# A change to a kernel

A Trainium2 kernel in Tile. Each change is traced through the code before it is run; then its result is given, and at the end why.

## The inputs

From the reference program:

~~~python
D_MODEL = 1024
BATCH = 1
SEQ = 256
DEPTH = 2
GRID_W = 64
NA_HEADS = 4
NA_HEAD_DIM = 64
NA_KH = 8
NA_KW = 16
NA_QB = 16
MLA_HEADS = 4
MLA_Q_LORA = 256
MLA_KV_LORA = 128
MLA_NOPE = 64
MLA_ROPE = 32
MLA_V = 64
GQA_HEADS = 8
GQA_KV_HEADS = 2
GQA_HEAD_DIM = 64
N_BRANCHES = 3
FFN_HIDDEN = -(-8 * D_MODEL // (3 * 256)) * 256
Q_BLOCK = 128
ROPE_THETA = 10000.0
AXIAL_THETA = 10000.0
NORM_EPS = 1e-6
N_MOD = 6
kernel_name = "hybrid_na_mla_gqa_encoder"
_drawn_inputs = setup_inputs
def setup_inputs(seed: int = 0) -> dict:
    key = jax.random.key(seed)
    ks = jax.random.split(key, 24)
    f32 = jnp.float32
    def w(k, shape, fan_in):
        return jax.random.normal(k, shape, f32) * fan_in ** -0.5
    def gain(k, shape):
        return 1.0 + 0.02 * jax.random.normal(k, shape, f32)
    L, D = DEPTH, D_MODEL
    return {
        "x": jax.random.normal(ks[0], (BATCH, SEQ, D), f32),
        "c": jax.random.normal(ks[1], (BATCH, D), f32),
        "ada_w": w(ks[2], (L, D, N_MOD * D), D),
        "ada_b": 0.02 * jax.random.normal(ks[3], (L, N_MOD * D), f32),
        "norm_mix_g": gain(ks[4], (L, D)),
        "norm_ffn_g": gain(ks[5], (L, D)),
        "w_in": w(ks[6], (L, D, _in_cols()), D),
        "na_rpb": 0.1 * jax.random.normal(ks[7], (L, NA_HEADS, 2 * NA_KH - 1, 2 * NA_KW - 1), f32),
        "mla_q_norm_g": gain(ks[8], (L, MLA_Q_LORA)),
        "mla_kv_norm_g": gain(ks[9], (L, MLA_KV_LORA)),
        "mla_w_uq": w(ks[10], (L, MLA_Q_LORA, MLA_HEADS * (MLA_NOPE + MLA_ROPE)), MLA_Q_LORA),
        "mla_w_ukv": w(ks[11], (L, MLA_KV_LORA, MLA_HEADS * (MLA_NOPE + MLA_V)), MLA_KV_LORA),
        "gqa_q_norm_g": gain(ks[12], (L, GQA_HEAD_DIM)),
        "gqa_k_norm_g": gain(ks[13], (L, GQA_HEAD_DIM)),
        "w_br_na": w(ks[14], (L, NA_HEADS * NA_HEAD_DIM, D), NA_HEADS * NA_HEAD_DIM),
        "w_br_mla": w(ks[15], (L, MLA_HEADS * MLA_V, D), MLA_HEADS * MLA_V),
        "w_br_gqa": w(ks[16], (L, GQA_HEADS * GQA_HEAD_DIM, D), GQA_HEADS * GQA_HEAD_DIM),
        "w_out": w(ks[17], (L, D, D), D),
        "ffn_w_gate_up": w(ks[18], (L, D, 2 * FFN_HIDDEN), D),
        "ffn_w_down": w(ks[19], (L, FFN_HIDDEN, D), FFN_HIDDEN),
        "final_norm_g": gain(ks[20], (D,)),
    }
def setup_inputs(seed=0):
    import zlib
    import numpy as np
    out = dict(_drawn_inputs(seed))
    spreads = {}
    factors = {'norm_mix_g': 6.47,
     'norm_ffn_g': 3.02,
     'na_rpb': 4.574,
     'mla_q_norm_g': 8.0,
     'mla_kv_norm_g': 8.0,
     'gqa_q_norm_g': 8.0,
     'gqa_k_norm_g': 8.0,
     'final_norm_g': 2.969}
    for name, (base, spread) in spreads.items():
        noise = np.random.default_rng([zlib.crc32(name.encode()), seed]).standard_normal(out[name].shape)
        drawn = base * np.exp(spread * noise) if base else spread * noise
        out[name] = __import__('jax').numpy.asarray(drawn.astype(out[name].dtype))
    for name, factor in factors.items():
        out[name] = (out[name] * factor).astype(out[name].dtype)
    return out
~~~

## The kernel

This version passes the check below. Parts that the changes do not touch are left out, as marked.

~~~python
from contextlib import ExitStack
import numpy as np
import concourse.bass as bass
import concourse.tile as tile
from concourse import mybir
from concourse._compat import with_exitstack
F32 = mybir.dt.float32
F32R = mybir.dt.float32r
AF = mybir.ActivationFunctionType
ALU = mybir.AluOpType
AX = mybir.AxisListType
P = 128
L = 2
S = 256
D = 1024
NT = S // P
KC = D // P
W = 64
EPS = 1e-6
NEG = -3.0e38
FF = 2816
FFC = FF // P
LAG = 4
DC = 9
DEF = 8
DH = 10
DM = 4
SD = 2
DO = 2
DG = 4
DN = 4
@with_exitstack
def encoder_kernel(ctx: ExitStack, tc: tile.TileContext, x, consts, cols, rows, ada_b, rpb, ada_w, w_in,
                   w_uq, w_ukv, w_na, w_mla, w_gqa, w_out, w_gu, w_dn, fng, out):
    nc = tc.nc
    cpool = ctx.enter_context(tc.tile_pool(name="cpool", bufs=1))
    act = ctx.enter_context(tc.tile_pool(name="act", bufs=2))
    rawp = ctx.enter_context(tc.tile_pool(name="rawp", bufs=5))
    spl = ctx.enter_context(tc.tile_pool(name="spl", bufs=7))
    s4p = ctx.enter_context(tc.tile_pool(name="s4p", bufs=12))
    s2p = ctx.enter_context(tc.tile_pool(name="s2p", bufs=2))
    tmp = ctx.enter_context(tc.tile_pool(name="tmp", bufs=6))
    ppl = ctx.enter_context(tc.tile_pool(name="ppl", bufs=4))
    modp = ctx.enter_context(tc.tile_pool(name="modp", bufs=2))
    smp = ctx.enter_context(tc.tile_pool(name="smp", bufs=4))
    psmm = ctx.enter_context(tc.tile_pool(name="psmm", bufs=4, space=bass.MemoryType.PSUM))
    pstp = ctx.enter_context(tc.tile_pool(name="pstp", bufs=3, space=bass.MemoryType.PSUM))
    pso = ctx.enter_context(tc.tile_pool(name="pso", bufs=1, space=bass.MemoryType.PSUM))
    uid = [0]
    def nm(s):
        uid[0] += 1
        return f"{s}_{uid[0]}"
    def t4(shape, dtype=F32):
        return s4p.tile(shape, dtype, tag="s4", name=nm("s4"))
    def t2(shape, dtype=F32):
        return tmp.tile(shape, dtype, tag="tm", name=nm("tm"))
    def sm(n):
        return smp.tile([P, n], F32, tag=f"sm{n}", name=nm("sm"))
    def tpb():
        return pstp.tile([P, 512], F32, tag="tp", name=nm("tp"))
    x_sb = cpool.tile([P, NT, D], F32, name="x_sb")
    NCOL = cols.shape[1]
    cols_sb = cpool.tile([P, NCOL], F32, name="cols_sb")
    nc.sync.dma_start(cols_sb, cols)
    NCON = consts.shape[1]
    con = cpool.tile([P, NCON], F32, name="con")
    nc.sync.dma_start(con, consts)
    o = 0
    axC = con[:, o:o + 128].rearrange("p (t d) -> p t d", t=NT); o += 128
    axS = con[:, o:o + 128].rearrange("p (t d) -> p t d", t=NT); o += 128
    mlC = con[:, o:o + 64].rearrange("p (t d) -> p t d", t=NT); o += 64
    mlS = con[:, o:o + 64].rearrange("p (t d) -> p t d", t=NT); o += 64
    mask = con[:, o:o + 64]; o += 64
    ident = con[:, o:o + P]; o += P
    ones = cpool.tile([P, 1], F32, name="ones")
    nc.vector.memset(ones, 1.0)
    onesr = cpool.tile([P, P], F32R, name="onesr")
    nc.vector.tensor_copy(onesr, ones.to_broadcast([P, P]))
    nhalf = cpool.tile([P, 8], F32, name="nhalf")
    nc.vector.memset(nhalf, -0.5)
    sc = cpool.tile([P, KC], F32, name="sc")
    nc.scalar.activation(sc, cols_sb[:, 0:KC], AF.Silu)
    def colp(l, kind, j0, n):
        base = KC + l * 64 + {"b": 0, "gm": 48, "gf": 56}[kind]
        return cols_sb[:, base + j0: base + j0 + n]
    def rstd_of(ms, n):
        r = sm(n)
        nc.gpsimd.tensor_tensor(out=r, in0=ms, in1=nhalf[:, 0:n], op=ALU.pow)
        return r
    mods = {}
    def col_mod(l, m, j0, n, acc):
        if (l, m) not in mods:
            mods[(l, m)] = modp.tile([P, KC], F32, tag=f"c{m}", name=nm("cm"))
        dst = mods[(l, m)][:, j0:j0 + n]
        ps = tpb()
        pv = ps.rearrange("p (j q) -> p j q", j=4)
        for j in range(n):
            nc.tensor.transpose(pv[:, j, :], acc[:, j * P:(j + 1) * P], ident)
        red = sm(4)[:, 0:n]
        nc.vector.tensor_reduce(out=red, in_=pv[:, 0:n, :], op=ALU.add, axis=AX.X)
        bcol = colp(l, "b", m * KC + j0, n)
        if m in (1, 4):
            r2 = sm(4)[:, 0:n]
            nc.vector.tensor_tensor(out=r2, in0=red, in1=bcol, op=ALU.add)
            g = colp(l, "gm" if m == 1 else "gf", j0, n)
            nc.vector.scalar_tensor_tensor(out=dst, in0=r2, scalar=1.0, in1=g, op0=ALU.add, op1=ALU.mult)
        else:
            nc.vector.tensor_tensor(out=dst, in0=red, in1=bcol, op=ALU.add)
    def ada_acc(acc, raw, kc0, nk):
        for j in range(nk):
            kc = kc0 + j
            if kc == 0:
                nc.vector.tensor_scalar_mul(acc, raw[:, j, :], sc[:, 0:1])
            else:
                nc.vector.scalar_tensor_tensor(out=acc, in0=raw[:, j, :], scalar=sc[:, kc:kc + 1], in1=acc,
                                               op0=ALU.mult, op1=ALU.add)
    def ada_quarter_load(l, m, q, u):
        c0 = m * D + q * 256
        raw = t4([P, 4, 256])
        nc.sync.dma_start(raw, ada_w[l, u * 512:(u + 1) * 512, c0:c0 + 256].rearrange("(k p) n -> p k n", p=P))
        return raw
    def ada_quarter_dve(l, ms, q, raws):
        accs = {m: modp.tile([P, 512], F32, tag="acc", name=nm("acc"))[:, 0:256] for m in ms}
        for kc in range(KC):
            for m in ms:
                ada_acc(accs[m], raws[(m, kc // 4)][:, kc % 4:kc % 4 + 1, :], kc, 1)
        for m in ms:
            col_mod(l, m, q * 2, 2, accs[m])
    def ada_quarter_pe(l, m, q, raws):
        if (l, m) not in mods:
            mods[(l, m)] = modp.tile([P, KC], F32, tag=f"c{m}", name=nm("cm"))
        ps = tpb()
        for kc in range(KC):
            nc.tensor.matmul(ps[0:1, 0:256], sc[:, kc:kc + 1], raws[(m, kc // 4)][:, kc % 4, :], start=(kc == 0),
                             stop=(kc == KC - 1))
        row = smp.tile([1, 256], F32, tag="row", name=nm("row"), bufs=1)
        nc.scalar.copy(row, ps[0:1, 0:256])
        pc = tpb()
        for j in range(2):
            nc.tensor.matmul(pc[:, j:j + 1], row[0:1, j * P:(j + 1) * P], ones[0:1, 0:1], start=True, stop=True)
        nc.vector.tensor_tensor(out=mods[(l, m)][:, q * 2:q * 2 + 2], in0=pc[:, 0:2],
                                in1=colp(l, "b", m * KC + q * 2, 2), op=ALU.add)
    def ada_units(l, m, hf, row):
        st = {}
        def unit(u):
            def go():
                if u == 0:
                    st["acc"] = modp.tile([P, 512], F32, tag="acc", name=nm("acc"))
                raw = rawp.tile([P, 2, 512], F32, tag="raw", name=nm("raw"))
                c0 = m * D + hf * 512
                nc.sync.dma_start(raw, ada_w[l, u * 256:(u + 1) * 256, c0:c0 + 512].rearrange("(k p) n -> p k n", p=P))
                ada_acc(st["acc"], raw, 2 * u, 2)
                if u == 3:
                    fin()
            return go
        def fin():
            acc = st["acc"]
            if not row:
                later(DG, lambda: col_mod(l, m, hf * 4, 4, acc))
                return
            if hf == 0:
                mods[(l, m)] = modp.tile([P, D], F32, tag="G", name=nm("G"), bufs=1)
            bb = t2([P, 512])
            c0 = m * D + hf * 512
            nc.sync.dma_start(bb, ada_b[l, c0:c0 + 512].partition_broadcast(P))
            ah, al = t2([P, 512], F32R), t2([P, 512], F32R)
            split_to(ah, al, acc)
            def b_():
                ps = tpb()
                nc.tensor.matmul(ps, onesr, ah, start=True, stop=False)
                nc.tensor.matmul(ps, onesr, al, start=False, stop=True)
                nc.vector.tensor_tensor(out=mods[(l, m)][:, hf * 512:(hf + 1) * 512], in0=ps, in1=bb, op=ALU.add)
            later(DG, b_)
        return [unit(u) for u in range(4)]
    def act_tiles():
        return (act.tile([P, KC, S], F32R, tag="hi", name=nm("hi")),
                act.tile([P, KC, S], F32R, tag="lo", name=nm("lo")))
    def split_to(hi_ap, lo_ap, src):
        nc.scalar.copy(hi_ap, src)
        nc.vector.tensor_tensor(out=lo_ap, in0=src, in1=hi_ap.bitcast(F32), op=ALU.subtract)
    def sumsq(t, hf, ss):
        junk = t2([P, 512])
        nc.scalar.activation(junk, x_sb[:, t, hf * 512:(hf + 1) * 512], AF.Square, scale=1.0 / 32.0,
                             accum_out=ss[:, hf:hf + 1])
    def x_rstd(t, ss):
        ms = sm(1)
        nc.gpsimd.tensor_scalar(out=ms, in0=ss[:, 0:1], scalar1=ss[:, 1:2], scalar2=EPS, op0=ALU.add, op1=ALU.add)
        return rstd_of(ms, 1)
    def x_scaled(t, r, hf):
        xs = t2([P, 512])
        nc.vector.tensor_scalar_mul(xs, x_sb[:, t, hf * 512:(hf + 1) * 512], r)
        return xs
    def transposed(xs):
        ps = tpb()
        pv = ps.rearrange("p (j q) -> p j q", j=4)
        for j in range(4):
            nc.tensor.transpose(pv[:, j, :], xs[:, j * P:(j + 1) * P], ident)
        return pv
    def modulate(t, kc0, n, xT, A, B, hT):
        full = t2([P, 512])
        fv = full.rearrange("p (j q) -> p j q", j=4)
        for j in range(n + 1):
            if j < n:
                kc = kc0 + j
                nc.scalar.activation(fv[:, j, :], xT[:, j, :], AF.Identity, scale=A[:, kc:kc + 1], bias=B[:, kc:kc + 1])
            if j >= 1:
                kc = kc0 + j - 1
                split_to(hT[0][:, kc, t * P:(t + 1) * P], hT[1][:, kc, t * P:(t + 1) * P], fv[:, j - 1, :])
    def norm(t, ss, A, B, hT):
        r = x_rstd(t, ss)
        xs = [x_scaled(t, r, hf) for hf in range(2)]
        def b_():
            for hf in range(2):
                modulate(t, hf * 4, 4, transposed(xs[hf]), A, B, hT)
        later(DN, b_)
    items = []
    state = {}
    def add(srcs, nk, n, mm, post=None, pre=()):
        items.append(dict(srcs=srcs, nk=nk, n=n, mm=mm, post=post, pre=list(pre)))
        return items[-1]
    def load_split(it):
        nk, n = it["nk"], it["n"]
        raw = rawp.tile([P, 2, 512], F32, tag="raw", name=nm("raw"))
        c = 0
        for src in it["srcs"]:
            w = src.shape[1]
            nc.sync.dma_start(raw[:, 0:nk, c:c + w], src.rearrange("(k p) n -> p k n", p=P))
            c += w
        if it.get("native"):
            it["w"] = raw
            return
        hi = spl.tile([P, 2, 512], F32R, tag="whi", name=nm("whi"))
        lo = spl.tile([P, 2, 512], F32R, tag="wlo", name=nm("wlo"))
        split_to(hi[:, 0:nk, 0:n], lo[:, 0:nk, 0:n], raw[:, 0:nk, 0:n])
        it["w"] = (hi, lo)
    def group(units_src, nkc, n, lhs, post, kc0=0, pres=None):
        ps = {}
        nu = (nkc + 1) // 2
        for u in range(nu):
            nk = min(2, nkc - 2 * u)
            def mm(t, it, u=u, nk=nk):
                if u == 0:
                    ps[t] = psmm.tile([P, 512], F32, tag="mm", name=nm("mm"))
                if it.get("native"):
                    for j in range(nk):
                        kc = 2 * u + j
                        nc.tensor.matmul(ps[t][:, 0:n], state["hF"][kc // 4][:, kc % 4, t * P:(t + 1) * P],
                                         it["w"][:, j, 0:n], start=(kc == 0), stop=(kc == nkc - 1))
                    return
                hi, lo = it["w"]
                for j in range(nk):
                    kc = 2 * u + j
                    first, last = kc == 0, kc == nkc - 1
                    nc.tensor.matmul(ps[t][:, 0:n], lhs(t, 0, kc), hi[:, j, 0:n], start=first, stop=False)
                    nc.tensor.matmul(ps[t][:, 0:n], lhs(t, 0, kc), lo[:, j, 0:n], start=False, stop=False)
                    nc.tensor.matmul(ps[t][:, 0:n], lhs(t, 1, kc), hi[:, j, 0:n], start=False, stop=last)
            pf = None
            if u == nu - 1:
                pf = lambda t: post(t, ps[t])
            add(units_src(u), nk, n, mm, pf)
    def lhs_of(T, off=0):
        return lambda t, part, kc: T[part][:, off + kc, t * P:(t + 1) * P]
    def kslice(w2d, c0, n):
        return lambda u: [w2d[u * 256:(u + 1) * 256, c0:c0 + n]]
    side = {}
    flush = set()
    cur = [0]
    deferred = []
    def later(k, fn):
        deferred.append((cur[0] + k, fn))
    def run_due(now):
        due = [f for d, f in deferred if d <= now]
        deferred[:] = [(d, f) for d, f in deferred if d > now]
        for f in due:
            f()
    def at(i, fn):
        side.setdefault(i, []).append(fn)
    ssn = {}
    def new_ss(key):
        ssn[key] = {t: smp.tile([P, 2], F32, tag="ss", name=nm("ss")) for t in range(NT)}
        return ssn[key]
    def layer(l):
# ... lines 283 to 285 left out
        i0 = len(items)
        def params():
            rw = cpool.tile([P, 512], F32, tag="rw", name=nm("rw"))
            nc.sync.dma_start(rw, rows[l].partition_broadcast(P))
            st["rw"] = rw
            for nme, g0 in (("q", 384), ("k", 448)):
                gC = cpool.tile([P, NT, 64], F32, tag=f"gC{nme}", name=nm("gC"))
                gS = cpool.tile([P, NT, 64], F32, tag=f"gS{nme}", name=nm("gS"))
# ... lines 294 to 303 left out
            st["kpe"] = cpool.tile([P, NT, 32], F32, tag="kpe", name=nm("kpe"))
            st["rq"] = cpool.tile([P, NT, 8], F32, tag="rq", name=nm("rq"))
        def na_bias():
            st["bias"] = []
            for t in range(NT):
# ... lines 309 to 319 left out
        def lazy(key, shape):
            if key not in st:
                st[key] = t4(shape)
            return st[key]
        win = w_in[l]
        def post_g1(t, ps):
# ... lines 326 to 339 left out
            nc.vector.scalar_tensor_tensor(out=cn[:, 256:384], in0=c[:, 256:384], scalar=r[:, 1:2], in1=rw[:, 256:384],
                                           op0=ALU.mult, op1=ALU.mult)
            def b_():
                tpt = tpb()
                tv = tpt.rearrange("p (j q) -> p j q", j=4)
# ... lines 345 to 359 left out
        def post_ga(t, ps):
            q = t2([P, 512])
            nc.scalar.copy(q, ps)
            def b_():
                tpt = tpb()
                tv = tpt.rearrange("p (j q) -> p j q", j=4)
                for j in range(4):
                    nc.tensor.transpose(tv[:, j, :], q[:, j * P:(j + 1) * P], ident)
                nc.scalar.copy(lazy("qkT", [P, 4, S])[:, :, t * P:(t + 1) * P], tv)
            later(DEF, b_)
        def rope64(dst, tmpv, xin, C, Sg, H):
            xv = xin.rearrange("p (h d) -> p h d", h=H)
            nc.vector.tensor_tensor(out=dst.rearrange("p (h d) -> p h d", h=H), in0=xv,
                                    in1=C.unsqueeze(1).to_broadcast([P, H, 64]), op=ALU.mult)
            x5 = xin.rearrange("p (h a b i) -> p h a b i", h=H, a=2, b=2)
            t5 = tmpv.rearrange("p (h a b i) -> p h a b i", h=H, a=2, b=2)
            s4 = Sg.rearrange("p (a b i) -> p a b i", a=2, b=2)
            for b in range(2):
                nc.vector.tensor_tensor(out=t5[:, :, :, b, :], in0=x5[:, :, :, 1 - b, :],
                                        in1=s4[:, :, b, :].unsqueeze(1).to_broadcast([P, H, 2, 16]), op=ALU.mult)
            nc.vector.tensor_tensor(out=dst, in0=dst, in1=tmpv, op=ALU.add)
        def post_gc(t, ps):
# ... lines 382 to 397 left out
            def b_():
                tpt = tpb()
                tv = tpt.rearrange("p (j q) -> p j q", j=4)
                for j in range(2):
                    nc.tensor.transpose(tv[:, j, :], rt[:, 256 + j * P:256 + (j + 1) * P], ident)
                if t == 0:
                    st["kcT"] = s2p.tile([P, 2, S], F32, tag="s2", name=nm("kcT"))
                nc.scalar.copy(st["kcT"][:, :, t * P:(t + 1) * P], tv[:, 0:2, :])
            later(DEF, b_)
        def post_gd(t, ps):
            q = t2([P, 512])
            nc.scalar.copy(q, ps)
            a = t2([P, 512])
            nc.scalar.activation(a, q, AF.Square, scale=0.125)
            ssq = sm(8)
            nc.vector.tensor_reduce(out=ssq, in_=a.rearrange("p (h d) -> p h d", h=8), op=ALU.add, axis=AX.X)
            ms = sm(8)
            nc.vector.tensor_scalar_add(ms, ssq, EPS)
            r = rstd_of(ms, 8)
            nc.gpsimd.tensor_scalar_mul(st["rq"][:, t, :], r, 0.125)
            rt = t2([P, 512])
            rope64(rt, a, q, st["gCq"][:, t, :], st["gSq"][:, t, :], 8)
            def b_():
                tpt = tpb()
                tv = tpt.rearrange("p (j q) -> p j q", j=4)
                for j in range(4):
                    nc.tensor.transpose(tv[:, j, :], rt[:, j * P:(j + 1) * P], ident)
                nc.scalar.copy(lazy("qcT", [P, 4, S])[:, :, t * P:(t + 1) * P], tv)
            later(DEF, b_)
        def heads_T(src, dst, t):
            tpt = tpb()
            tv = tpt.rearrange("p (j q) -> p j q", j=4)
            for h in range(4):
                nc.tensor.transpose(tv[0:96, h, :], src[:, h * 96:(h + 1) * 96], ident)
            nc.scalar.copy(dst[0:96, :, t * P:(t + 1) * P], tv[0:96, :, :])
        def post_uq(t, ps):
            q = t2([P, 384])
            nc.scalar.copy(q, ps[:, 0:384])
            qv = q.rearrange("p (h d) -> p h d", h=4)
            pe = qv[:, :, 64:96]
            a = t2([P, 2, 4, 32])
            nc.vector.tensor_tensor(out=a[:, 0], in0=pe, in1=mlC[:, t, :].unsqueeze(1).to_broadcast([P, 4, 32]),
                                    op=ALU.mult)
            for b in range(2):
                nc.vector.tensor_tensor(out=a[:, 1, :, b * 16:(b + 1) * 16], in0=pe[:, :, (1 - b) * 16:(2 - b) * 16],
                                        in1=mlS[:, t, b * 16:(b + 1) * 16].unsqueeze(1).to_broadcast([P, 4, 16]),
                                        op=ALU.mult)
            nc.vector.tensor_tensor(out=pe, in0=a[:, 0], in1=a[:, 1], op=ALU.add)
            later(DEF, lambda: heads_T(q, lazy("qmT", [P, 4, S]), t))
        def post_ukv(t, ps):
            pv = ps.rearrange("p (h u d) -> p h u d", h=4, u=2)
            if t == 0:
                st["vb"] = s2p.tile([P, NT, 256], F32, tag="s2", name=nm("vb"))
            k = t2([P, 384])
            kv = k.rearrange("p (h d) -> p h d", h=4)
            nc.scalar.copy(st["vb"][:, t, :].rearrange("p (h d) -> p h d", h=4), pv[:, :, 1, :])
            nc.scalar.copy(kv[:, :, 0:64], pv[:, :, 0, :])
            nc.vector.tensor_copy(kv[:, :, 64:96], st["kpe"][:, t, :].unsqueeze(1).to_broadcast([P, 4, 32]))
            later(DEF, lambda: heads_T(k, lazy("kmT", [P, 4, S]), t))
        hlhs = lambda t, part, kc: st["hT"][part][:, kc, t * P:(t + 1) * P]
        clhs = lambda off: (lambda t, part, kc: st["cT"][t][:, part, off + kc, :])
        group(kslice(win, 768, 416), 8, 416, hlhs, post_g1)
        group(kslice(win, 0, 512), 8, 512, hlhs, post_ga)
        iGC = len(items)
        group(lambda u: [win[u * 256:(u + 1) * 256, 512:768], win[u * 256:(u + 1) * 256, 1696:1952]], 8, 512, hlhs,
              post_gc)
        if l == 0:
            a, b = items[i0:i0 + 4], items[i0 + 4:i0 + 8]
            items[i0:i0 + 8] = [v for ab in zip(a, b) for v in ab]
            for v in items[i0:i0 + 8]:
                v["native"] = True
        group(lambda u: [w_uq[l]], 2, 384, clhs(0), post_uq)
        group(lambda u: [w_ukv[l]], 1, 512, clhs(2), post_ukv)
        iGD = len(items)
        group(kslice(win, 1184, 512), 8, 512, hlhs, post_gd)
        iG = len(items)
        st["gate"] = {}
        def post_gate(gi):
            def f(t, ps):
                if t == 0:
                    st["gate"][gi] = t4([P, NT, 512])
                nc.scalar.activation(st["gate"][gi][:, t, :], ps, AF.Tanh, scale=0.5)
            return f
        for gi in range(6):
            group(kslice(win, 1952 + gi * 512, 512), 8, 512, hlhs, post_gate(gi))
        iB = len(items)
        def attn_head(branch, h):
            d = {}
            hs = h % 4
            def s1():
                if branch == "na":
                    r0 = (h % 2) * 64
                    rows_ = slice(r0, r0 + 64)
                    q = lambda t: st["qkT"][rows_, h // 2, t * P:(t + 1) * P]
                    k = st["qkT"][rows_, 2 + h // 2, :]
                elif branch == "mla":
                    q = lambda t: st["qmT"][0:96, h, t * P:(t + 1) * P]
                    k = st["kmT"][0:96, h, :]
                else:
                    r0 = (h % 2) * 64
                    rows_ = slice(r0, r0 + 64)
# ... lines 499 to 504 left out
                pt = ppl.tile([P, NT, S], F32, tag="pp", name=nm("P"))
# ... lines 506 to 525 left out
                if hs == 0:
                    st["rs"] = smp.tile([P, NT, 4], F32, tag="rs", name=nm("rs"))
# ... lines 528 to 532 left out
            def s2():
                tp_ = tpb()
                tv = tp_.rearrange("p (k q) -> p k q", k=NT)
                for k in range(NT):
                    for t in range(NT):
                        nc.tensor.transpose(tv[:, k, t * P:(t + 1) * P], d["pt"][:, t, k * P:(k + 1) * P], ident)
                ptT = ppl.tile([P, NT, S], F32, tag="pp", name=nm("PT"))
                if h % 2 == 0:
                    nc.vector.tensor_copy(ptT, tv)
                else:
                    nc.scalar.copy(ptT, tv)
                d["ptT"] = ptT
            def s3():
                ptT = d["ptT"]
                if hs == 0:
                    st["o"] = pso.tile([P, 512], F32, tag="o", name=nm("o"))
                ov = st["o"].rearrange("p (t h d) -> p t h d", t=NT, h=4)
                for t in range(NT):
                    for k in range(NT):
                        if branch == "na":
                            v = st["gcv"][:, k, h * 64:(h + 1) * 64]
                        elif branch == "mla":
                            v = st["vb"][:, k, h * 64:(h + 1) * 64]
                        else:
                            v = st["gcv"][:, k, 384 + (h // 4) * 64:384 + (h // 4 + 1) * 64]
                        nc.tensor.matmul(ov[:, t, hs, :], ptT[:, k, t * P:(t + 1) * P], v, start=(k == 0),
                                         stop=(k == NT - 1))
                if hs == 3:
                    rc = smp.tile([P, NT, 4], F32, tag="rc", name=nm("rc"))
                    nc.vector.reciprocal(rc, d["rs"])
                    on = t2([P, 512])
                    nv = on.rearrange("p (t h d) -> p t h d", t=NT, h=4)
                    nc.vector.tensor_tensor(out=nv, in0=ov, in1=rc.unsqueeze(3).to_broadcast([P, NT, 4, 64]), op=ALU.mult)
                    if st.get("oT") is None:
                        st["oT"] = act_tiles()
                    def b_():
                        tp2 = tpb()
                        t2v = tp2.rearrange("p (j q) -> p j q", j=2)
                        for j in range(2):
                            for t in range(NT):
                                nc.tensor.transpose(t2v[:, j, t * P:(t + 1) * P],
                                                    on[:, t * 256 + j * P:t * 256 + (j + 1) * P], ident)
                        c0 = {"na": 0, "mla": 2, "gqa": 4 + 2 * (h // 4)}[branch]
                        split_to(st["oT"][0][:, c0:c0 + 2, :], st["oT"][1][:, c0:c0 + 2, :], t2v)
                    later(DO, b_)
            return s1, s2, s3
        tasks = [attn_head("na", h) for h in range(4)] + [attn_head("mla", h) for h in range(4)] \
            + [attn_head("gqa", h) for h in range(8)]
        s = iG
        span = (iB - 2) - s
        seq = []
        for i in range(len(tasks) + 2):
            for stage in range(3):
                if 0 <= i - stage < len(tasks):
                    seq.append(tasks[i - stage][stage])
        for i, f in enumerate(seq):
            at(s + (i * span) // len(seq), f)
        flush.add(i0)
        at(i0, params)
        at(i0 + 8, na_bias)
        st["m"] = {}
        def post_br(bi, cg):
            def f(t, ps):
                g = st["gate"][bi * 2 + cg][:, t, :]
                if bi == 0:
                    m = t2([P, 512])
                    st["m"][t] = m
                    nc.vector.scalar_tensor_tensor(out=m, in0=g, scalar=1.0, in1=ps, op0=ALU.add, op1=ALU.mult)
                    return
                m = st["m"][t]
                y = t2([P, 512])
                nc.vector.scalar_tensor_tensor(out=y, in0=g, scalar=1.0, in1=ps, op0=ALU.add, op1=ALU.mult)
                nc.gpsimd.tensor_tensor(out=m, in0=m, in1=y, op=ALU.add)
                if bi == 2:
                    if st.get("mT") is None:
                        st["mT"] = act_tiles()
                    def b_():
                        tpt = tpb()
                        tv = tpt.rearrange("p (j q) -> p j q", j=4)
                        for j in range(4):
                            nc.tensor.transpose(tv[:, j, :], m[:, j * P:(j + 1) * P], ident)
                        hi = st["mT"][0][:, cg * 4:cg * 4 + 4, t * P:(t + 1) * P]
                        lo = st["mT"][1][:, cg * 4:cg * 4 + 4, t * P:(t + 1) * P]
                        nc.scalar.mul(hi, tv, 0.5)
                        nc.vector.scalar_tensor_tensor(out=lo, in0=tv, scalar=0.5, in1=hi.bitcast(F32), op0=ALU.mult,
                                                       op1=ALU.subtract)
                    later(DM, b_)
            return f
# ... lines 621 to 626 left out
        def post_res(key, m, after, half=None):
            def f_(cg):
                def f(t, ps):
                    G = mods[(l, m)][:, cg * 512:(cg + 1) * 512]
                    xa = x_sb[:, t, cg * 512:(cg + 1) * 512]
                    y = t2([P, 512])
                    nc.vector.tensor_tensor(out=y, in0=ps, in1=G, op=ALU.mult)
                    nc.vector.tensor_tensor(out=xa, in0=xa, in1=y, op=ALU.add)
                    if key not in ssn:
                        new_ss(key)
                    sumsq(t, cg, ssn[key][t])
                    if cg == 1:
                        after(t)
                    elif half:
                        half(t)
                return f
            return f_
        def after_mix(t):
            if t == 0:
                st["h2T"] = act_tiles()
            norm(t, ssn[(l, "f")][t], mods[(l, 4)], mods[(l, 3)], st["h2T"])
# ... lines 648 to 656 left out
        def hid_out(gi, n, t, sgv, up):
            hd = t2([P, 512])
            nc.vector.tensor_tensor(out=hd[:, 0:n], in0=sgv, in1=up, op=ALU.mult)
            nj = n // P
            def b_():
                tpt = tpb()
                tv = tpt.rearrange("p (j q) -> p j q", j=4)
                for j in range(nj):
                    nc.tensor.transpose(tv[:, j, :], hd[:, j * P:(j + 1) * P], ident)
                ht = t4([P, 2, 4, P], F32R)
                st["hid"][(gi, t)] = ht
                split_to(ht[:, 0, 0:nj], ht[:, 1, 0:nj], tv[:, 0:nj])
            later(DH, b_)
        def post_gt(gi):
            def f(t, ps):
                sg = t2([P, 512])
                nc.scalar.activation(sg, ps, AF.Silu)
                st["sg"][(gi, t)] = sg
            return f
        def post_up(gi):
            return lambda t, ps: hid_out(gi, 512, t, st["sg"][(gi, t)], ps)
        def post_last(t, ps):
            sg = t2([P, 512])
            nc.scalar.activation(sg[:, 0:256], ps[:, 0:256], AF.Silu)
            hid_out(5, 256, t, sg[:, 0:256], ps[:, 256:512])
# ... lines 682 to 692 left out
                    s_["hT"] = act_tiles()
# ... lines 694 to 704 left out
        def half_ffn(t):
            if l + 1 == L:
                xg = ppl.tile([P, 512], F32, tag="pp", name=nm("xg"))
                nc.gpsimd.tensor_tensor(out=xg, in0=x_sb[:, t, 0:512], in1=state["fng"][:, 0:512], op=ALU.mult)
                state.setdefault("xg", {})[t] = xg
        dlhs = lambda t, part, kc: st["hid"][(kc // 4, t)][:, part, kc % 4, :]
        pr2 = post_res((l, "n"), 5, after_ffn, half_ffn)
        for cg in range(2):
            group(kslice(w_dn[l], cg * 512, 512), FFC, 512, dlhs, pr2(cg))
        iE = len(items)
        def spread(units, a, b):
            n = len(units)
            for i, f in enumerate(units):
                at(a + (i * (b - a)) // n, f)
        spread([f for m, row in ((2, True), (4, False), (3, False)) for hf in range(2) for f in ada_units(l, m, hf, row)],
               i0 + 24, iB + 4)
        un = [f for hf in range(2) for f in ada_units(l, 5, hf, True)]
        if l + 1 < L:
            un += [f for m in (1, 0) for hf in range(2) for f in ada_units(l + 1, m, hf, False)]
        else:
            def load_fng():
                f = t4([P, D])
                nc.sync.dma_start(f, fng.partition_broadcast(P))
                state["fng"] = f
            at(iF + 30, load_fng)
        spread(un, iF + 10, iD)
    state[0] = {"hT": None}
    ss0 = new_ss((0, "m"))
    for l in range(L):
        layer(l)
    xT0 = {}
    rawq = {}
    def first_a():
        for u in range(2):
            rawq[(1, u)] = ada_quarter_load(0, 1, 0, u)
        for t in range(NT):
            nc.sync.dma_start(x_sb[:, t, :], x[t * P:(t + 1) * P, :])
        for u in range(2):
            rawq[(0, u)] = ada_quarter_load(0, 0, 0, u)
        for t in range(NT):
            for hf in range(2):
                sumsq(t, hf, ss0[t])
            r = x_rstd(t, ss0[t])
            for hf in range(2):
                xT0[(t, hf)] = ppl.tile([P, 4, P], F32, tag="pp", name=nm("xT"))
                nc.scalar.copy(xT0[(t, hf)], transposed(x_scaled(t, r, hf)))
        state[0]["hT"] = act_tiles()
    def first_q(q):
        if q == 0:
            ada_quarter_dve(0, (1,), 0, rawq)
            ada_quarter_pe(0, 0, 0, rawq)
        else:
            raws = {(m, u): ada_quarter_load(0, m, q, u) for u in range(2) for m in (1, 0)}
            ada_quarter_dve(0, (1, 0), q, raws)
        A, B, hT = mods[(0, 1)], mods[(0, 0)], state[0]["hT"]
        if q % 2 == 0:
            state.setdefault("hF", []).append(spl.tile([P, 4, S], F32, tag="wlo" if q else "whi", name=nm("hF")))
        hF = state["hF"][q // 2]
        for j in range(2):
            kc = 2 * q + j
            for t in range(NT):
                nc.scalar.activation(hF[:, kc % 4, t * P:(t + 1) * P], xT0[(t, q // 2)][:, kc % 4, :], AF.Identity,
                                     scale=A[:, kc:kc + 1], bias=B[:, kc:kc + 1])
        k0 = (2 * q) % 4
        later(SD, lambda: split_to(hT[0][:, 2 * q:2 * q + 2, :], hT[1][:, 2 * q:2 * q + 2, :], hF[:, k0:k0 + 2, :]))
    def run_mm(t, i):
        it = items[i]
        it["mm"](t, it)
        if it["post"]:
            it["post"](t)
    def step(t, i):
        run_due(cur[0])
        run_mm(t, i)
        cur[0] += 1
    pend = []
    for i, it in enumerate(items):
        if i in flush:
            while pend:
                step(1, pend.pop(0))
        if i == 0:
            first_a()
            first_q(0)
        if i < 6 and i % 2 == 0:
            first_q(i // 2 + 1)
        for f in side.get(i, ()):
            f()
        load_split(it)
        if len(pend) >= LAG:
            step(1, pend.pop(0))
        step(0, i)
        pend.append(i)
        if i < 8:
            step(1, pend.pop(0))
    while pend:
        step(1, pend.pop(0))
    run_due(10 ** 9)
def _tables():
    f = np.float32
    t = np.arange(S)
    pos_t, pos_r, pos_c = t.astype(f), (t // W).astype(f), (t % W).astype(f)
    def cs(pos):
        half = 16
        inv = f(1.0) / (f(10000.0) ** (np.arange(half, dtype=f) / f(half)))
        ang = (pos[:, None] * inv[None, :]).astype(f)
        c, s = np.cos(ang).astype(f), np.sin(ang).astype(f)
        return np.concatenate([c, c], 1), np.concatenate([-s, s], 1)
# ... lines 811 to 814 left out
    def tok(a):
        return a.reshape(NT, P, -1).transpose(1, 0, 2).reshape(P, -1)
    q = np.arange(P) % W
    ws = np.clip(q - 8, 0, W - 16)
    kc = np.arange(W)
    valid = (kc[None, :] >= ws[:, None]) & (kc[None, :] < ws[:, None] + 16)
    mask = np.where(valid, 0.0, NEG).astype(f)
    return np.ascontiguousarray(np.concatenate([tok(axC), tok(axS), tok(mC), tok(mS), mask, np.eye(P, dtype=f)], 1),
# ... lines 823 to 825 left out
    def col(v):
        return v.reshape(-1, P).T
# ... lines 828 to 840 left out
def kernel(**inputs):
# ... lines 842 to 845 left out
    for name, arr in _layout(inputs):
        arr = np.ascontiguousarray(arr)
        arrays[f"in_{name}_dram"] = arr
        args.append(nc.dram_tensor(f"in_{name}_dram", arr.shape, mybir.dt.from_np(arr.dtype), kind="ExternalInput").ap())
    args.append(nc.dram_tensor("out_0_dram", (S, D), F32, kind="ExternalOutput").ap())
# ... lines 851 to 855 left out
~~~

## The check

Each version is built for the chip and then run in the instruction-level simulator with its race detector on. The run must end, and the outputs must be finite and agree with the reference within bounds. A version can fail by a data race, a semaphore race, a deadlock, NaN or inf, wrong values, a read of memory that it has not written, or a refusal by the build. The simulator fills memory that was never written with NaN and refuses most reads of bytes that still belong to an earlier tile. Tile gives a tile its slot at its first write; tiles of one tag take their slots in the order in which the code first writes them, while other ready work may be reordered; a deadlock over slots is found when the kernel is built.

## Change 1, to the kernel above

~~~diff
--- before.py
+++ after.py
@@ -25,7 +25,6 @@
 DEF = 8
 DH = 10
 DM = 4
-SD = 2
 DO = 2
 DG = 4
 DN = 4
@@ -62,6 +61,8 @@
     NCOL = cols.shape[1]
     cols_sb = cpool.tile([P, NCOL], F32, name="cols_sb")
     nc.sync.dma_start(cols_sb, cols)
+    for t in range(NT):
+        nc.sync.dma_start(x_sb[:, t, :], x[t * P:(t + 1) * P, :])
     NCON = consts.shape[1]
     con = cpool.tile([P, NCON], F32, name="con")
     nc.sync.dma_start(con, consts)
@@ -114,32 +115,6 @@
             else:
                 nc.vector.scalar_tensor_tensor(out=acc, in0=raw[:, j, :], scalar=sc[:, kc:kc + 1], in1=acc,
                                                op0=ALU.mult, op1=ALU.add)
-    def ada_quarter_load(l, m, q, u):
-        c0 = m * D + q * 256
-        raw = t4([P, 4, 256])
-        nc.sync.dma_start(raw, ada_w[l, u * 512:(u + 1) * 512, c0:c0 + 256].rearrange("(k p) n -> p k n", p=P))
-        return raw
-    def ada_quarter_dve(l, ms, q, raws):
-        accs = {m: modp.tile([P, 512], F32, tag="acc", name=nm("acc"))[:, 0:256] for m in ms}
-        for kc in range(KC):
-            for m in ms:
-                ada_acc(accs[m], raws[(m, kc // 4)][:, kc % 4:kc % 4 + 1, :], kc, 1)
-        for m in ms:
-            col_mod(l, m, q * 2, 2, accs[m])
-    def ada_quarter_pe(l, m, q, raws):
-        if (l, m) not in mods:
-            mods[(l, m)] = modp.tile([P, KC], F32, tag=f"c{m}", name=nm("cm"))
-        ps = tpb()
-        for kc in range(KC):
-            nc.tensor.matmul(ps[0:1, 0:256], sc[:, kc:kc + 1], raws[(m, kc // 4)][:, kc % 4, :], start=(kc == 0),
-                             stop=(kc == KC - 1))
-        row = smp.tile([1, 256], F32, tag="row", name=nm("row"), bufs=1)
-        nc.scalar.copy(row, ps[0:1, 0:256])
-        pc = tpb()
-        for j in range(2):
-            nc.tensor.matmul(pc[:, j:j + 1], row[0:1, j * P:(j + 1) * P], ones[0:1, 0:1], start=True, stop=True)
-        nc.vector.tensor_tensor(out=mods[(l, m)][:, q * 2:q * 2 + 2], in0=pc[:, 0:2],
-                                in1=colp(l, "b", m * KC + q * 2, 2), op=ALU.add)
     def ada_units(l, m, hf, row):
         st = {}
         def unit(u):
@@ -175,9 +150,9 @@
     def act_tiles():
         return (act.tile([P, KC, S], F32R, tag="hi", name=nm("hi")),
                 act.tile([P, KC, S], F32R, tag="lo", name=nm("lo")))
-    def split_to(hi_ap, lo_ap, src):
+    def split_to(hi_ap, lo_ap, src, eng=None):
         nc.scalar.copy(hi_ap, src)
-        nc.vector.tensor_tensor(out=lo_ap, in0=src, in1=hi_ap.bitcast(F32), op=ALU.subtract)
+        (eng or nc.vector).tensor_tensor(out=lo_ap, in0=src, in1=hi_ap.bitcast(F32), op=ALU.subtract)
     def sumsq(t, hf, ss):
         junk = t2([P, 512])
         nc.scalar.activation(junk, x_sb[:, t, hf * 512:(hf + 1) * 512], AF.Square, scale=1.0 / 32.0,
@@ -226,27 +201,18 @@
             w = src.shape[1]
             nc.sync.dma_start(raw[:, 0:nk, c:c + w], src.rearrange("(k p) n -> p k n", p=P))
             c += w
-        if it.get("native"):
-            it["w"] = raw
-            return
         hi = spl.tile([P, 2, 512], F32R, tag="whi", name=nm("whi"))
         lo = spl.tile([P, 2, 512], F32R, tag="wlo", name=nm("wlo"))
-        split_to(hi[:, 0:nk, 0:n], lo[:, 0:nk, 0:n], raw[:, 0:nk, 0:n])
+        split_to(hi[:, 0:nk, 0:n], lo[:, 0:nk, 0:n], raw[:, 0:nk, 0:n], nc.gpsimd if it.get("pool") else nc.vector)
         it["w"] = (hi, lo)
-    def group(units_src, nkc, n, lhs, post, kc0=0, pres=None):
+    def group(units_src, nkc, n, lhs, post, bank=None):
         ps = {}
         nu = (nkc + 1) // 2
         for u in range(nu):
             nk = min(2, nkc - 2 * u)
             def mm(t, it, u=u, nk=nk):
                 if u == 0:
-                    ps[t] = psmm.tile([P, 512], F32, tag="mm", name=nm("mm"))
-                if it.get("native"):
-                    for j in range(nk):
-                        kc = 2 * u + j
-                        nc.tensor.matmul(ps[t][:, 0:n], state["hF"][kc // 4][:, kc % 4, t * P:(t + 1) * P],
-                                         it["w"][:, j, 0:n], start=(kc == 0), stop=(kc == nkc - 1))
-                    return
+                    ps[t] = bank(t) if bank else psmm.tile([P, 512], F32, tag="mm", name=nm("mm"))
                 hi, lo = it["w"]
                 for j in range(nk):
                     kc = 2 * u + j
@@ -458,18 +424,18 @@
         clhs = lambda off: (lambda t, part, kc: st["cT"][t][:, part, off + kc, :])
         group(kslice(win, 768, 416), 8, 416, hlhs, post_g1)
         group(kslice(win, 0, 512), 8, 512, hlhs, post_ga)
-        iGC = len(items)
         group(lambda u: [win[u * 256:(u + 1) * 256, 512:768], win[u * 256:(u + 1) * 256, 1696:1952]], 8, 512, hlhs,
-              post_gc)
+              post_gc, bank=(lambda t: tpb() if t else pso.tile([P, 512], F32, tag="o", name=nm("o"))) if l == 0 else None)
         if l == 0:
-            a, b = items[i0:i0 + 4], items[i0 + 4:i0 + 8]
-            items[i0:i0 + 8] = [v for ab in zip(a, b) for v in ab]
-            for v in items[i0:i0 + 8]:
-                v["native"] = True
+            g = [items[i0 + 4 * j:i0 + 4 * j + 4] for j in range(3)]
+            for v in g[2]:
+                v["pool"] = True
+            items[i0:i0 + 12] = [v for abc in zip(*g) for v in abc]
+            group(kslice(win, 1184, 512), 8, 512, hlhs, post_gd)
         group(lambda u: [w_uq[l]], 2, 384, clhs(0), post_uq)
         group(lambda u: [w_ukv[l]], 1, 512, clhs(2), post_ukv)
-        iGD = len(items)
-        group(kslice(win, 1184, 512), 8, 512, hlhs, post_gd)
+        if l > 0:
+            group(kslice(win, 1184, 512), 8, 512, hlhs, post_gd)
         iG = len(items)
         st["gate"] = {}
         def post_gate(gi):
@@ -588,8 +554,8 @@
         for i, f in enumerate(seq):
             at(s + (i * span) // len(seq), f)
         flush.add(i0)
-        at(i0, params)
-        at(i0 + 8, na_bias)
+        at(i0 + (7 if l == 0 else 0), params)
+        at(i0 + (12 if l == 0 else 8), na_bias)
         st["m"] = {}
         def post_br(bi, cg):
             def f(t, ps):
@@ -733,40 +699,55 @@
     for l in range(L):
         layer(l)
     xT0 = {}
-    rawq = {}
-    def first_a():
-        for u in range(2):
-            rawq[(1, u)] = ada_quarter_load(0, 1, 0, u)
-        for t in range(NT):
-            nc.sync.dma_start(x_sb[:, t, :], x[t * P:(t + 1) * P, :])
-        for u in range(2):
-            rawq[(0, u)] = ada_quarter_load(0, 0, 0, u)
+    def first_x():
         for t in range(NT):
             for hf in range(2):
                 sumsq(t, hf, ss0[t])
             r = x_rstd(t, ss0[t])
             for hf in range(2):
-                xT0[(t, hf)] = ppl.tile([P, 4, P], F32, tag="pp", name=nm("xT"))
-                nc.scalar.copy(xT0[(t, hf)], transposed(x_scaled(t, r, hf)))
+                if t == 0:
+                    xT0[hf] = t4([P, 4, S])
+                nc.scalar.copy(xT0[hf][:, :, t * P:(t + 1) * P], transposed(x_scaled(t, r, hf)))
         state[0]["hT"] = act_tiles()
-    def first_q(q):
-        if q == 0:
-            ada_quarter_dve(0, (1,), 0, rawq)
-            ada_quarter_pe(0, 0, 0, rawq)
-        else:
-            raws = {(m, u): ada_quarter_load(0, m, q, u) for u in range(2) for m in (1, 0)}
-            ada_quarter_dve(0, (1, 0), q, raws)
+        mods[(0, 1)] = modp.tile([P, KC], F32, tag="c1", name=nm("cm"))
+        mods[(0, 0)] = modp.tile([P, KC], F32, tag="c0", name=nm("cm"))
+    def first_loads(q):
+        raws = []
+        for v in range(4):
+            raw = t4([P, 2, 2, 256])
+            for mi, m in enumerate((1, 0)):
+                c0 = m * D + q * 256
+                nc.sync.dma_start(raw[:, :, mi, :], ada_w[0, v * 256:(v + 1) * 256, c0:c0 + 256].rearrange(
+                    "(k p) n -> p k n", p=P))
+            raws.append(raw.rearrange("p k m n -> p k (m n)"))
+        return raws
+    def first_q(q, raws):
+        acc = modp.tile([P, 512], F32, tag="acc", name=nm("acc"))
+        for v in range(4):
+            ada_acc(acc, raws[v], 2 * v, 2)
+        pv = tpb().rearrange("p (j q) -> p j q", j=4)
+        for j in range(4):
+            nc.tensor.transpose(pv[:, j, :], acc[:, j * P:(j + 1) * P], ident)
+        red = sm(4)
+        nc.vector.tensor_reduce(out=red, in_=pv, op=ALU.add, axis=AX.X)
+        k0 = 2 * q
         A, B, hT = mods[(0, 1)], mods[(0, 0)], state[0]["hT"]
-        if q % 2 == 0:
-            state.setdefault("hF", []).append(spl.tile([P, 4, S], F32, tag="wlo" if q else "whi", name=nm("hF")))
-        hF = state["hF"][q // 2]
+        r2 = sm(2)
+        nc.vector.tensor_tensor(out=r2, in0=red[:, 0:2], in1=colp(0, "b", KC + k0, 2), op=ALU.add)
+        nc.vector.scalar_tensor_tensor(out=A[:, k0:k0 + 2], in0=r2, scalar=1.0, in1=colp(0, "gm", k0, 2), op0=ALU.add,
+                                       op1=ALU.mult)
+        nc.vector.tensor_tensor(out=B[:, k0:k0 + 2], in0=red[:, 2:4], in1=colp(0, "b", k0, 2), op=ALU.add)
+        full = t2([P, 2, S])
         for j in range(2):
-            kc = 2 * q + j
-            for t in range(NT):
-                nc.scalar.activation(hF[:, kc % 4, t * P:(t + 1) * P], xT0[(t, q // 2)][:, kc % 4, :], AF.Identity,
-                                     scale=A[:, kc:kc + 1], bias=B[:, kc:kc + 1])
-        k0 = (2 * q) % 4
-        later(SD, lambda: split_to(hT[0][:, 2 * q:2 * q + 2, :], hT[1][:, 2 * q:2 * q + 2, :], hF[:, k0:k0 + 2, :]))
+            kc = k0 + j
+            xv = xT0[q // 2][:, kc % 4, :]
+            nc.scalar.activation(hT[0][:, kc, :], xv, AF.Identity, scale=A[:, kc:kc + 1], bias=B[:, kc:kc + 1])
+            nc.vector.tensor_scalar(out=full[:, j, :], in0=xv, scalar1=A[:, kc:kc + 1], scalar2=B[:, kc:kc + 1],
+                                    op0=ALU.mult, op1=ALU.add)
+        for j in range(2):
+            kc = k0 + j
+            nc.vector.tensor_tensor(out=hT[1][:, kc, :], in0=full[:, j, :], in1=hT[0][:, kc, :].bitcast(F32),
+                                    op=ALU.subtract)
     def run_mm(t, i):
         it = items[i]
         it["mm"](t, it)
@@ -782,10 +763,11 @@
             while pend:
                 step(1, pend.pop(0))
         if i == 0:
-            first_a()
-            first_q(0)
-        if i < 6 and i % 2 == 0:
-            first_q(i // 2 + 1)
+            raws = first_loads(0)
+            first_x()
+            first_q(0, raws)
+        elif i < 12 and i % 3 == 0:
+            first_q(i // 3, first_loads(i // 3))
         for f in side.get(i, ()):
             f()
         load_split(it)
@@ -793,7 +775,7 @@
             step(1, pend.pop(0))
         step(0, i)
         pend.append(i)
-        if i < 8:
+        if i < 12:
             step(1, pend.pop(0))
     while pend:
         step(1, pend.pop(0))
~~~

### Trace

1. The hunks in order.
- `SD` is removed.
- The `x_sb` loads move to the top.
- `ada_quarter_load/dve/pe` are removed, with their `s4`, `acc`, `tp` and `row` tiles.
- `split_to` gains `eng`.
- `load_split` loses the native path; "pool" items subtract on GpSimd.
- `group` gains `bank` and loses the native matmuls.
- Layer 0: gc accumulates in `pso` tag `o` (t=0) and `pstp` tag `tp` (t=1). g1, ga and gc are interleaved over items 0..11, and gd moves to items 12..15.
- In layer 0, `params` moves to item 7 and `na_bias` to item 12.
- New `first_x`, `first_loads`, `first_q` use `s4`, `acc`, `tp`, `sm4`, `sm2`, `sm1`, `tm`, `c0`, `c1`, `hi`, `lo`.
- Main loop: `first_q` at i = 0, 3, 6, 9; t=1 runs at once for i < 12.

2. Are the `hT` chunks written before they are read? Item i < 12 is group i%3, unit u = i//3, and reads kc = 2u, 2u+1. `first_q(q)` writes kc = 2q, 2q+1 at i = 3q, ahead of `load_split` and `step`. Item 0 reads kc 0, 1 from q=0. Item 5 reads kc 2, 3 from q=1 at i=3. Item 11 reads kc 6, 7 from q=3 at i=9. The writes are now direct, so the old deferred split and its delay are not needed.

3. Indices in `first_q`. `raw[:, :, mi, :]` holds rows v·256 + k·128 + p, so kc = 2v+j matches `sc[:, kc]`. Columns 0:256 of `acc` are m=1 and 256:512 are m=0. Hence `red[:, 0:2]` is the scale and pairs with `colp(0, "b", KC + k0, 2)`, and `red[:, 2:4]` is the shift and pairs with `colp(0, "b", k0, 2)`. `xT0[q // 2][:, kc % 4, :]` for q=3 gives hf=1, j = 2, 3, i.e. kc 6, 7. Both t halves of `xT0[hf]` are written in `first_x`. The merged view `(m n)` is contiguous, 512 elements.

4. Numerics of the split. hi is ScalarE's rounded `scale·x+bias`, and `full` is VectorE's mult then add. lo = full − hi, so hi + lo reproduces `full` to fp32 rounding. `full` is a separate `tm` tile, with no overlap with `hT`.

5. GpSimd subtract. `raw`, `hi` and `lo` are all in SBUF. The Trainium skill, "PSUM — Partial Sum Buffer", bars GpSimd only from PSUM, and `eng` is passed only from `load_split`. Whether a float32r output from GpSimd is accepted, the Trainium skill does not say; this stays a small refusal risk.

6. `params` at item 7. Its first printed consumers are posts, which fire at u=3: `post_g1` at item 9, `post_gc` at 11. Side functions run before `load_split`, so `rw`, `gC`, `gS`, `kpe` and `rq` exist by then.

7. `psmm`, 4 slots. g1 t0, t1 and ga t0, t1 take all four; gc is kept out by `bank`. `post_g1` and `post_ga` read them at items 9 and 10, before gd asks at item 12. Layer 1 has `bank=None` and only moves gd's position back to where it was.

8. Does holding `tp` from item 2 to item 11 block? gc t=1 keeps one of 3 slots. Each `first_q` `pv` is released by its `tensor_reduce`, which needs only its own transposes. Two slots rotate, provided a tile takes any free slot. The single `o` slot is read by `post_gc(0)` at item 11, long before attention's first `s3`. No cycle arises from the printed lines. Each group has a bank to itself, so no `start=True` clears another group's bits.

9. `s4`, 12 slots of 4 KiB. At i=0: 4 raws and 2 `xT0`. Each later `first_loads` adds 4, released by `ada_acc`. The peak of 2 + 8 with prefetch fits, and further loads wait on VectorE work that depends on nothing later.

10. Timing of deferred work. For i < 12 there are two steps per item, so item i runs at cur = 2i and 2i+1. `run_due(cur[0])` precedes the matmul of each step.
- `post_g1`: cur 18, 19. Its delay line is left out; `DC = 9` is used by no printed line and would give 27, 28.
- `post_ga`: cur 20, 21, due 28, 29.
- `post_gc`: cur 22, 23; the printed `later(DEF, b_)` is due 30, 31.
- Items 12..15 (gd t0) run at cur 24..27, `pend` fills to 4, and `post_gd(0)` fires at 27, due 35.
- i=16: t1 of item 12 at cur 28, uq t0 at 29, ≥ 27.
- i=17: t1 of 13 at 30, ukv t0 at 31. i=18: 32, 33. i=19: t1 of 15 at 34 (`post_gd(1)`), then 35. uq t1 runs at 36.
The reads of `cT` come after its deferred write for any delay up to 11.

11. `tm`, 6 slots: which tiles wait on deferred readers? `post_g1` shows `c` and `cn`, and `post_gc` shows `rt`; their allocations are left out. If these are `t2` tiles, as `q` and `rt` are in the printed posts, then before cur 27 the held ones include `cn`×2 (until 27, 28), `post_ga` `q`×2 (until 28, 29) and gc `rt`×2 (until 30, 31): at least six.
- `post_gc(1)` at cur 23 starts with at least five held. It needs a slot for `rt`. At most one slot is free.
- Slots free only through the deferred transposes. The g1 transposes need only `cn` and a `tp` slot. Those tiles are written later in code than gc t=1's bank, which is already allotted. Other ready work may be reordered, so the scheduler can pull them ahead.
- Later `tp` order: g1 b_(0), g1 b_(1), ga b_(0), ga b_(1), then gc b_. The first four need no new printed `tm` tile and run through the two free `tp` slots, releasing four `tm` slots. If g1's `b_` itself took a `tm` tile, it would queue behind gc's tiles and could close a cycle; `cT` is shaped like `hid`, a `t4` tile, and that line is left out.

12. Attention in layer 0. iG = 18 as before (12+4+1+1). `seq[0]` runs at i=18, after cur 31, so `qkT` (28, 29) is complete. `na_bias` at 12 precedes it. `s3` needs `gcv`, written at item 11. The seq has 48 entries over span 22; mla head 0 is entry 9, at item 22, cur ≈ 40. Is `qmT` ready? uq t0 is due 37, but uq t1 posts at 36, due 44, and ukv t1 posts at 38, due 46.
- Entry count: i=0 gives 1, i=1 gives 2, i=2 and i=3 give 3 each, so mla `s1` is entry 9; 9·22//48 = 4, item 22.
- Before step (i=22) the last cur is 39, with only dues ≤ 39 run: `qmT` t0 (37) and `kmT` t0 (31+8 = 39).
- `k = st["kmT"][0:96, h, :]` spans all 256 columns, and columns 128:256 are written at cur 46.

13. The old code as a check on the count. There items 0..7 were double-stepped, gc was 8..11, uq 12, ukv 13. cur was 16..19 for items 8..11, then two per item. uq t1 ran at i=16, cur 28, due 36; ukv t1 at cur 30, due 38. Before i=22 the last cur was 39, so both were written. The change moves them four items later with no shift of the attention schedule.

14. Weighing. In code order, mla head 0 reads columns 128:256 of `kmT` and `qmT` before `heads_T(…, t=1)` writes them. Tile orders the later write after the read, on every schedule. The score matmul line is left out, but `k` is printed full width. The `tm` deadlock and the GpSimd float32r refusal would come first at build but are only possible. The forecast is a read of unwritten or stale `s4` bytes.

Verdict before the run: it reads memory that it has not written, or goes out of bounds (chance of passing: 4 in 100).

### Result

The version read memory that it had not written, or went out of bounds.

~~~text
RuntimeError: Attempt to read data for sbuf tensor s4_233_983 (id: 208) accessed memory that's potentially conflicting with
  - s4_95_480 (line 53, id: 94)
~~~

## Trying a fix

Step 12 found it: `s4_233_983` (id 208) is likely `qmT` or `kmT`, whose columns 128:256 still belong to `s4_95_480` (id 94, `t4`, line 53). Both t=1 `heads_T` calls must run by cur 39. A shorter layer-0 delay leaves the item order and attention schedule alone.

~~~diff
--- before.py
+++ after.py
@@ -410,5 +410,5 @@
                                         op=ALU.mult)
             nc.vector.tensor_tensor(out=pe, in0=a[:, 0], in1=a[:, 1], op=ALU.add)
-            later(DEF, lambda: heads_T(q, lazy("qmT", [P, 4, S]), t))
+            later(DEF if l else 1, lambda: heads_T(q, lazy("qmT", [P, 4, S]), t))
         def post_ukv(t, ps):
             pv = ps.rearrange("p (h u d) -> p h u d", h=4, u=2)
@@ -420,5 +420,5 @@
             nc.scalar.copy(kv[:, :, 0:64], pv[:, :, 0, :])
             nc.vector.tensor_copy(kv[:, :, 64:96], st["kpe"][:, t, :].unsqueeze(1).to_broadcast([P, 4, 32]))
-            later(DEF, lambda: heads_T(k, lazy("kmT", [P, 4, S]), t))
+            later(DEF if l else 1, lambda: heads_T(k, lazy("kmT", [P, 4, S]), t))
         hlhs = lambda t, part, kc: st["hT"][part][:, kc, t * P:(t + 1) * P]
         clhs = lambda off: (lambda t, part, kc: st["cT"][t][:, part, off + kc, :])
~~~

The t=1 posts at cur 36 and 38 now fall due at 37 and 39, before item 22 issues MLA head 0; layer 1 keeps its delay. `tm` tiles `q` and `k` are released sooner, and `qmT` and `kmT` take `s4` slots before `qcT`, after the startup raws are free. No space is added. Changed `s4` and `tp` order could expose a slot cycle, or the first error may hide wrong values; both seem unlikely. Chance of passing: 88 in 100.

The patched version passed the check.

The pass confirms that both t=1 writes now precede the reads. The patched version was not run on a chip. The patch cures the fault, giving up seven steps of distance between post and transposes for `qmT` and `kmT` in layer 0. "must run by cur 39" holds only while MLA head 0 stays at item 22; a later item would do too. The `kmT` due step, 39, leaves no margin. Which tile was refused stays open.

## Why change 1 failed

The rule comes from the check: most reads of bytes that still belong to an earlier tile are refused. Tile keeps the code's order of a read and a later write, so no schedule helps. Before the change uq and ukv stood at items 12 and 13, which made the t=1 writes due at 36 and 38, ahead of item 22. If the left-out score matmul reads `k` at its printed width, a chip is harmed too: heads 0 to 2 would score against stale keys.

The trace in hindsight. The forecast was right, and steps 12 and 13 decided it. Steps 10 and 11 rested on left-out lines (the `post_g1` delay, the `tm` tiles of `post_g1` and `post_gc`), step 12 on the unprinted score matmul and `gcv` write.

The run reached a read in the simulator, so the build found no `tm` deadlock and accepted the GpSimd float32r subtract. The patched version keeps that subtract, and its pass shows that the patch's new `s4` and `tp` order closed no slot cycle and that the first error hid no wrong values.

To carry over. When groups are reordered in a kernel whose writes are deferred by a step count and whose readers are placed by item index, recount the due step of the last token tile's deferred write against the first reader's item.
